# A change to a kernel

A Trainium2 kernel in raw Bass. Each change is traced through the code before it is run; then its result is given, and at the end why.

## The inputs

From the reference program:

~~~python
D_MODEL = 1024
BATCH = 1
SEQ = 256
DEPTH = 4
CHUNK = 64
QBLOCK = 128
ROPE_THETA = 10000.0
EPS = 1e-6
N_MIXERS = 3
N_A = (DEPTH + 2) // 3
N_B = (DEPTH + 1) // 3
N_C = DEPTH // 3
A_WIDTH = D_MODEL
CONV_WIDTH = 3
B_HEADS = 16
B_HEAD_DIM = 64
B_WIDTH = B_HEADS * B_HEAD_DIM
IDX_HEADS = 8
IDX_DIM = 64
IDX_ROPE_DIM = 32
TOPK_MAX = 256
B_IN_COLS = 4 * B_WIDTH + IDX_HEADS * IDX_DIM + IDX_DIM + IDX_HEADS
C_HEADS = 16
C_Q_LORA = 384
C_KV_LORA = 256
C_NOPE = 64
C_ROPE = 32
C_V = 64
C_QK = C_NOPE + C_ROPE
C_WIDTH = C_HEADS * C_V
C_IN_COLS = C_Q_LORA + C_KV_LORA + C_ROPE + C_WIDTH
DEPTH_2 = 2
N_MIXERS_2 = 2
EXPAND = 2
D_INNER = EXPAND * D_MODEL
POOL_WINDOWS = (2, 4, 8, 16)
N_POOL_GROUPS = len(POOL_WINDOWS)
POOL_GROUP_DIM = D_INNER // N_POOL_GROUPS
SB_HEADS = 16
SB_QK_DIM = 64
SB_V_DIM = D_INNER // SB_HEADS
SB_QK_WIDTH = SB_HEADS * SB_QK_DIM
Q_BLOCK = 128
RMS_EPS = 1e-6
N_POOL_LAYERS = (DEPTH_2 + 1) // 2
N_SB_LAYERS = DEPTH_2 // 2
def setup_inputs(seed=0):
    out = dict(first_inputs(seed))
    for name, value in second_inputs(seed + 1).items():
        if name != "x":
            out[name + "_2"] = value
    return out
def setup_inputs(seed=0):
    import zlib
    import numpy as np
    out = dict(_drawn_inputs(seed))
    spreads = {}
    factors = {'b_norm': 2.781,
     'b_q_norm': 8.0,
     'b_k_norm': 8.0,
     'c_norm': 8.0,
     'c_q_lat_norm': 8.0,
     'c_kv_lat_norm': 8.0,
     'c_q_norm': 8.0,
     'c_k_norm': 8.0,
     'norm_g_2': 4.042,
     'pool_scale_2': 7.192,
     'norm_f_2': 2.712}
    for name, (base, spread) in spreads.items():
        noise = np.random.default_rng([zlib.crc32(name.encode()), seed]).standard_normal(out[name].shape)
        drawn = base * np.exp(spread * noise) if base else spread * noise
        out[name] = __import__('jax').numpy.asarray(drawn.astype(out[name].dtype))
    for name, factor in factors.items():
        out[name] = (out[name] * factor).astype(out[name].dtype)
    return out
~~~

## The kernel

This version passes the check below. Parts that the changes do not touch are left out, as marked.

~~~python
from contextlib import ExitStack
import numpy as np
import concourse.bass as bass
from concourse import mybir
F32 = mybir.dt.float32
F32R = mybir.dt.float32r
I32 = mybir.dt.int32
ACT = mybir.ActivationFunctionType
ALU = mybir.AluOpType
ds = bass.ds
P = 128
D = 1024
T = 256
NK = D // P
NT = T // P
SLOT = 4096
# ... lines 17 to 22 left out
W384 = 384
# ... lines 24 to 26 left out
A0, B0, C0, A1, P0, S0, END = 0, 10, 22, 32, 42, 58, 74
# ... lines 28 to 48 left out
        self.eng, self.sem, self.n, self.reg, self.per = eng, sem, 0, None, 0
# ... lines 50 to 59 left out
def build(nc, a, out):
    ctx = ExitStack()
    with ctx:
# ... lines 63 to 65 left out
        def put(name, shape, dt=F32):
# ... lines 67 to 70 left out
        raw = [put(f"raw{i}", [P, SLOT]) for i in range(2)]
        whi = [put(f"whi{i}", [P, SLOT], F32R) for i in range(2)]
        wlo = [put(f"wlo{i}", [P, SLOT], F32R) for i in range(2)]
        xT = put("xT", [P, NK, T])
        xh_at = base[0]
        xh, xl = put("xh", [P, NK, T], F32R), put("xl", [P, NK, T], F32R)
# ... lines 77 to 97 left out
        score = at("score", [P, W384], F32, arena_at + 37 * tile_bytes)
        relu = [at(f"relu{i}", [P, W384], F32, arena_at + 37 * tile_bytes + 4 * W384 * (i + 1)) for i in range(2)]
# ... lines 100 to 107 left out
        lat_scrap = at("lat_scrap", [P, 2, 4, W384], F32, arena_at + 13 * tile_bytes)
# ... lines 109 to 121 left out
        mask = put("mask", [P, W384])
        pick = put("pick", [P, W384])
# ... lines 124 to 130 left out
        work = put("work", [P, 6, W384])
        qraw = [at("qraw0", [P, 8, 96], F32, work_at), at("qraw1", [P, 8, 96], F32, work_at + 8 * W384),
# ... lines 133 to 139 left out
        acc = ctx.enter_context(nc.psum_tensor("acc", [P, 4, 512], F32))
        aux = ctx.enter_context(nc.psum_tensor("aux", [P, 4, 512], F32))
        sems = {}
        def sem(name):
            if name not in sems:
                sems[name] = ctx.enter_context(nc.semaphore(name))
            return sems[name]
        landed = [sem("landed0"), sem("landed1")]
        hi_ready, lo_ready = sem("hi_ready"), sem("lo_ready")
        unit_done = sem("unit_done")
        block = ctx.enter_context(nc.Block())
        def acc_tile(s, n):
            return acc[:, 2 * s + n // 2, (n % 2) * T:(n % 2) * T + T]
# ... lines 153 to 168 left out
        def c_heads(n, s, g):
            return hf[:, n, s, :].rearrange("p (t g h) -> p t g h", t=NT, g=2)[:, :, g, :]
        def c_bank(e):
            return (acc[:, 0, :], acc[:, 1, :], aux[:, 2, :], aux[:, 3, :])[e % 4]
# ... lines 173 to 177 left out
        def k_square(e):
            return arena[:, 44 + e % 4, :]
# ... lines 180 to 186 stand in the diff
        def heads96(bank):
            return bank[0:96, :].rearrange("p (n t) -> p n t", n=2)
        TOKEN_UNITS = (B0, B0 + 2, B0 + 3, B0 + 4, B0 + 5)
        TOKEN_TILES = (32, 0, 8, 4, 12)
        def turned_bank(j):
            return aux[:, 2 + j % 2, :] if j < 8 else acc[:, 1, :]
# ... lines 193 to 204 left out
        for first in (A0 + 8, B0 + 10, C0 + 8, A1 + 8):
            shapes[first] = shapes[first + 1] = (4, 1024)
        for first in (P0 + 12, S0 + 12):
            for u in range(first, first + 4):
                shapes[u] = (4, 1024)
        def unit_shape(u):
            return shapes.get(u, (8, 512))
        def half_cut(u):
# ... lines 213 to 219 stand in the diff
        def free_slot(eng, u):
            eng.wait_ge(lo_ready, 2 * u - 2)
        @block.sync
        def _(sp):
# ... lines 224 to 228 left out
            def slot(u, k, c):
                return raw[u % 2][:, 0:k * c].rearrange("p (k c) -> p k c", k=k)
# ... lines 231 to 240 left out
            def conv_layer(u0, j):
                src = a["a_w_in"][j].rearrange("(k p) (s c) -> s p k c", p=P, s=4)
                quad = a["a_w_in"][j].rearrange("(k p) (s c) -> p k s c", p=P, s=4)
                def first_tile(u, k):
                    return sp.dma_start(raw[u][:, 512 * k:512 * k + 512].rearrange("p (s c) -> p s c", s=4),
                                        quad[:, k, :, P * u:P * u + P])
                def whole(dst, f, signal):
                    to = dst[:, :].rearrange("p (k c) -> p k c", k=8)
                    for s in range(4):
                        sp.dma_start(to[:, :, s * P:s * P + P], src[s][:, :, f * P:f * P + P]).then_inc(signal, 16)
                def step(b, f, guard):
                    dst = slot(b, 8, 512)
                    if guard is not None:
                        sp.wait_ge(lo_ready, guard)
# ... lines 255 to 275 left out
            for half in range(2):
                c = slice(512 * half, 512 * half + 512)
# ... lines 278 to 314 left out
        def _(act):
            me = Chain(act, sem("act_chain"))
            A = nc.scalar.activation
            def small_inputs(first):
# ... lines 319 to 321 left out
                for col, name, c in rows[:1] if first else rows[1:]:
                    act.dma_start(grow[col:col + c, 0, :], a[name].rearrange("(n c) -> n c", c=P))\
                        .then_inc(sem("a_norm_in" if first else "grow_in"), 16)
                if first:
# ... lines 326 to 334 left out
            def first_quarter(u, q):
                c = slice(1024 * q, 1024 * q + 1024)
                act.wait_ge(sem(f"first_in{q}" if u == 0 else f"second_in{q}"), 32)
                A(whi[u][:, c], raw[u][:, c], ACT.Copy).then_inc(sem("first_hi") if q % 2 == 0 else hi_ready, 1)
            def split_half(b, lo, hi, third=False):
                A(whi[b][:, lo:hi], (raw_third if third else raw[b])[:, lo:hi], ACT.Copy).then_inc(hi_ready, 1)
            def split_quarter(u, q):
                if q == 0:
                    act.wait_ge(landed[u % 2], 64 * (u // 2))
                    act.wait_ge(unit_done, u - 1)
                c = half_cut(u)[1] // 4
                ins = A(whi[u % 2][:, c * q:c * q + c], raw[u % 2][:, c * q:c * q + c], ACT.Copy)
                if q % 2:
                    ins.then_inc(hi_ready, 1)
            def split(u, part=(0, 1)):
                cut, end = half_cut(u)
                if 0 in part:
                    act.wait_ge(landed[u % 2], 64 * (u // 2))
                    if u >= 2:
                        act.wait_ge(unit_done, u - 1)
                    split_half(u % 2, 0, cut)
                if 1 in part:
                    split_half(u % 2, cut, end)
            def renorm(m, gain):
                if gain is not None:
                    for n in range(NK):
                        act.wait_ge(sem("x_ready"), 4 * m + n // 2 + 1)
                        A(xh[:, n, :], xT[:, n, :], ACT.Copy, scale=G[:, gain + n:gain + n + 1])\
# ... lines 363 to 369 left out
            def root(m, log=False):
                act.wait_ge(sem("ms_ready"), m + 1)
                if log:
                    me.link(A(rT[:, 2:4], rT[:, 0:2], ACT.Ln))
                    A(rT[:, 4:6], rT[:, 2:4], ACT.Exp, scale=-0.5).then_inc(sem("sd_ready"), 1)
                    return
                A(rT[:, 2:4], rT[:, 0:2], ACT.Sqrt).then_inc(sem("sd_ready"), 1)
# ... lines 377 to 408 left out
                    .then_inc(sem("trig_ready"), 1)
            root(0)
# ... lines 411 to 417 stand in the diff
                for j in (2 * e, 2 * e + 1):
                    if j >= 4:
                        act.wait_ge(sem("turned"), j - 3)
                    A(raw_slot(j), acc[:, 2 * (TOKEN_UNITS[e] % 2) + j % 2, :], ACT.Copy, scale=rT[:, 4 + j % 2:5 + j % 2])\
# ... lines 422 to 433 left out
                        .then_inc(sem("tok_out"), 1)
            def half_root(g):
# ... lines 436 to 442 stand in the diff
            act.wait_ge(unit_done, B0 + 2)
            A(kif[:, :], acc[0:72, 2, 0:T], ACT.Copy).then_inc(sem("ki_flat"), 1)
            split(B0 + 3, (0,))
            act.wait_ge(sem("ki_row"), 1)
            for t in range(NT):
                A(kis[:, t, 0:64], acc[:, 3, 72 * t:72 * t + 64], ACT.Copy, scale=rT[:, 4 + t:5 + t])
                A(wi[:, t, :], acc[:, 3, 72 * t + 64:72 * t + 72], ACT.Copy, scale=rT[:, 4 + t:5 + t])\
# ... lines 450 to 459 left out
            for h in range(8):
# ... lines 461 to 463 left out
                A(relu[h % 2][:, :], aux[:, h % 2, 0:W384], ACT.Relu).then_inc(sem("idx_relu"), 1)
# ... lines 465 to 477 left out
            split(B0 + 7, (0,))
            token_squares(4)
# ... lines 480 to 487 stand in the diff
                    A(v[:, t, 512 * n:512 * n + 512], acc[:, 2 * s + t, :], ACT.Copy,
                      scale=rT[:, 4 + t:5 + t]).then_inc(sem("v_ready"), 1)
            values(vB, B0 + 6, 0, 0)
            def silu(t, n, count):
                act.wait_ge(sem("z_raw"), count)
# ... lines 493 to 499 stand in the diff
                    if layer == 0 and i == 4:
                        values(vB, B0 + 8, 1, 1)
                    if layer == 0 and i == 2:
                        token_out(4)
                    if i < HEADS:
# ... lines 505 to 508 left out
                        A(L[:, P:W384], L[:, P:W384], ACT.Exp, bias=st[:, 1:2], scale=nf[:, HEADS + i:HEADS + i + 1],
                          accum_out=st[:, 3:4]).then_inc(sem("exp_ready"), 1)
                    if 2 <= i <= HEADS + 1:
# ... lines 512 to 515 left out
                        A(work[:, 2 + h % 2, :], aux[:, 2 + h % 2, 0:W384], ACT.Copy)\
                            .then_inc(sem("pt_ready"), 1)
                    if layer == 0 and i in SPARSE_SPLITS:
                        split_quarter(*SPARSE_SPLITS[i])
                    if layer == 0 and i == 11:
                        silu(28, 4, 2)
                        nc.scalar.preload_act_table_set("natural_log_exp_and_others")
                    if layer == 1 and i < 2:
# ... lines 524 to 532 stand in the diff
            split(C0 + 1)
            def latent_square(t, bank, lo, hi, n):
                A(lat_scrap[:, t, n, 0:hi - lo], acc[:, bank, lo:hi], ACT.Square, accum_out=lss[:, 2 * n + t:2 * n + t + 1])\
                    .then_inc(sem("lat_sq"), 1)
            def turn_copy(i):
                act.wait_ge(sem("head_turned"), i + 1)
                dst, gain = turn_out(i)
                A(dst, heads96(turn_bank(i)), ACT.Copy, scale=G[0:96, gain:gain + 1]).then_inc(sem("turn_out_a"), 1)
            def log_root(src, dst, wait, count, signal):
                act.wait_ge(sem(wait), count)
                me.link(A(dst, src, ACT.Ln))
                A(dst, dst, ACT.Exp, scale=-0.5).then_inc(sem(signal), 1)
# ... lines 545 to 549 left out
            root(2, log=True)
# ... lines 551 to 556 left out
            log_root(lms[:, :], lfac[:, :], "lat_ms", 1, "lat_root")
            split(C0 + 3, (0,))
            act.wait_ge(sem("lat_f"), 1)
            A(lat[:, 0, 384:640], acc[:, 0, 48:304], ACT.Copy, scale=lfac[:, 0:1])
            A(krs[:, 0, :], acc[:, 0, 304:336], ACT.Copy, scale=rT[:, 4:5])
            A(lat[:, 0, 336:384], acc[:, 0, 0:48], ACT.Copy, scale=lfac[:, 2:3])
            A(lat[:, 0, 0:336], acc[:, 2, 0:336], ACT.Copy, scale=lfac[:, 2:3]).then_inc(sem("lat_a"), 1)
# ... lines 564 to 571 left out
            nc.scalar.preload_act_table_set("natural_log_exp_and_others")
            for c in range(4):
# ... lines 574 to 587 left out
                if c == 2:
                    log_root(c_heads(0, 1, 0), c_heads(1, 1, 0), "k_ms", 1, "k_root")
            split(C0 + 5)
            for c in range(4):
                name, count = q_signal(2 * c)
                act.wait_ge(sem(name), count)
# ... lines 594 to 607 stand in the diff
                    log_root(c_heads(0, 0, 0), c_heads(1, 0, 0), "q_ms", 1, "q_root")
                    turn_copy(0)
                    turn_copy(2)
            turn_copy(4)
            log_root(c_heads(0, 0, 1), c_heads(1, 0, 1), "q_ms", 2, "q_root")
# ... lines 613 to 619 stand in the diff
            split(A1 + 1)
            root(3)
# ... lines 622 to 624 left out
            root(4)
# ... lines 626 to 646 left out
            root(5)
# ... lines 648 to 654 left out
            nc.scalar.preload_act_table_set("natural_log_exp_and_others")
            for i in range(HEADS + 1):
                if i in FILLED:
                    kind, n = FILLERS[FILLED.index(i)]
                    if kind == "v":
                        values(vS, S0 + 6 + FILLED.index(i), n, 1)
# ... lines 661 to 666 left out
                if i < 14:
                    split_quarter(S0 + 7 + i // 2, i % 2 * 2)
# ... lines 669 to 674 left out
                if i < 14:
                    split_quarter(S0 + 7 + i // 2, i % 2 * 2 + 1)
                if i - 1 in FILLED and FILLERS[FILLED.index(i - 1)][0] == "z":
                    n = FILLERS[FILLED.index(i - 1)][1]
                    silu(32 + 4 * n, 4, 9 + n)
                    nc.scalar.preload_act_table_set("natural_log_exp_and_others")
# ... lines 681 to 683 left out
            root(6)
            act.wait_ge(sem("rt_ready"), 7)
            for t in range(NT):
                act.wait_ge(sem("out_psum"), 2 * t + 1)
                A(yrow[:, t, 0:512], acc[:, 2 * t, :], ACT.Copy, scale=rT[:, 4 + t:5 + t])\
                    .then_inc(sem("row_ready"), 1)
        @block.vector
        def _(dve):
            me = Chain(dve, sem("dve_chain"))
            V = nc.vector
            TT, TS, STT = V.tensor_tensor, V.tensor_scalar, V.scalar_tensor_tensor
            def split_half(b, lo, hi, third=False):
                TT(wlo[b][:, lo:hi], (raw_third if third else raw[b])[:, lo:hi], whi[b][:, lo:hi].bitcast(F32),
                   ALU.subtract).then_inc(lo_ready, 1)
            def first_quarter(u, q):
                c = slice(1024 * q, 1024 * q + 1024)
                if q % 2 == 0:
                    dve.wait_ge(sem("first_hi"), 2 * u + q // 2 + 1)
                else:
                    dve.wait_ge(hi_ready, 2 * u + q // 2 + 1)
                TT(wlo[u][:, c], raw[u][:, c], whi[u][:, c].bitcast(F32), ALU.subtract)\
                    .then_inc(sem("first_lo") if q % 2 == 0 else lo_ready, 1)
            def split_quarter(u, q):
                if q % 2 == 0:
                    dve.wait_ge(hi_ready, 2 * u + 1 + q // 2)
                c = half_cut(u)[1] // 4
                c = slice(c * q, c * q + c)
                ins = TT(wlo[u % 2][:, c], raw[u % 2][:, c], whi[u % 2][:, c].bitcast(F32), ALU.subtract)
                if q % 2:
                    ins.then_inc(lo_ready, 1)
            def split(u, part=(0, 1)):
                cut, end = half_cut(u)
                if 0 in part:
                    dve.wait_ge(hi_ready, 2 * u + 1)
                    split_half(u % 2, 0, cut)
                if 1 in part:
                    dve.wait_ge(hi_ready, 2 * u + 2)
                    split_half(u % 2, cut, end)
            def renorm(m, gain):
                for c in range(5):
                    if c < 4:
# ... lines 725 to 731 left out
                        src = (acc[:, 2 + c, :] if c < 2 else aux[:, c - 2, :]) if m in (2, 3) else aux[:, c, :]
# ... lines 733 to 737 left out
                    if c and gain is not None:
                        dve.wait_ge(sem("x_ready"), 4 * m + c)
                        for n in (2 * c - 2, 2 * c - 1):
                            dve.wait_ge(sem("xh_ready"), 8 * m + n + 1)
                            STT(xl[:, n, :], xT[:, n, :], G[:, gain + n:gain + n + 1], xh[:, n, :].bitcast(F32),
                                ALU.mult, ALU.subtract).then_inc(sem("xl_ready"), 1)
# ... lines 744 to 759 left out
            def factor(m, square=False, spread=True, log=False):
                dve.wait_ge(sem("ssq_done"), m + 1)
                TS(rT[:, 0:2], aux[:, 0, 0:2], 1.0 / D, EPS, ALU.mult, ALU.add).then_inc(sem("ms_ready"), 1)
                dve.wait_ge(sem("ms_ready"), m + 1)
                dve.wait_ge(sem("sd_ready"), m + 1)
                if not log:
                    me.link(V.reciprocal(rT[:, 4:6], rT[:, 2:4]))
                newton(rT[:, 4:6], rT[:, 0:2], rT[:, 6:8]).then_inc(sem("rt_ready"), 1)
                if spread:
                    spread_copy(m, square)
# ... lines 770 to 777 left out
            def take(u, t, name, scale=None, s=None, space=acc):
# ... lines 779 to 787 left out
            me.link(V.tensor_copy(G[:, 0:16], acc[:, 3, 0:16]))
# ... lines 789 to 795 left out
            factor(0, square=True)
            def conv_layer(u0, j2, k):
# ... lines 798 to 801 left out
                def step(b, j, u):
# ... lines 803 to 807 left out
                    dve.wait_ge(hi_ready, u * 2 + 5)
# ... lines 809 to 814 left out
                    dve.wait_ge(hi_ready, u * 2 + 6)
# ... lines 816 to 824 left out
                me.leave(3)
            conv_layer(A0, 0, 0)
# ... lines 827 to 834 stand in the diff
                    t, n = j % 2, 16 if e == 0 else 32
                    dve.wait_ge(sem("tok_raw"), j + 1)
                    if j >= 2:
                        dve.wait_ge(sem("tok_done"), j - 1)
                    raw, turn = by_head(raw_slot(j)), by_head(turn_slot(j))
                    sin = idx_tab[:, 1, t, :] if e == 0 else qk_tab[:, 1 - e % 2, 1, t, :]
                    TT(turn[:, :, 0:n], raw[:, :, n:2 * n], over_heads(sin[:, 0:n]), ALU.mult)
                    TT(turn[:, :, n:2 * n], raw[:, :, 0:n], over_heads(sin[:, n:2 * n]), ALU.mult)\
# ... lines 843 to 876 left out
            for h in range(8):
                dve.wait_ge(sem("idx_relu"), h + 1)
                for t, (lo, hi) in enumerate(((0, P), (P, W384))):
# ... lines 880 to 898 left out
            def top64(lo, hi):
                s = score[:, lo:hi]
                me.link(STT(s, mask[:, lo:hi], HIDDEN / NEG, s, ALU.mult, ALU.add))
                for _ in range(TOPK // 8):
                    me.link(V.max(top8[:, :], s))
                    me.link(V.match_replace(s, top8[:, :], s, TAKEN))
                TS(pick[:, lo:hi], s, (HIDDEN + TAKEN) / 2, NEG, ALU.is_gt, ALU.mult).then_inc(sem("picked"), 1)
            dve.wait_ge(sem("mask_in"), 16)
            top64(0, P)
            split(B0 + 6, (0,))
# ... lines 909 to 922 stand in the diff
                dve.wait_ge(sem("z_ready"), gates)
                dve.wait_ge(sem("yl_ready"), gate_n[0])
# ... lines 925 to 927 left out
            def softmax_heads(layer, bias, z0):
                h0 = HEADS * layer
# ... lines 930 to 936 stand in the diff
                        gate(t, z0, acc[:, 0, T * (t % 2):T * (t % 2) + T], h0 + 2 * t + 2, 2 * layer + 1 + t // 4)
                    if i < HEADS:
# ... lines 939 to 942 left out
                        for n, (lo, hi) in enumerate(((0, P), (P, W384))):
# ... lines 944 to 948 left out
                    if 1 <= i <= HEADS:
                        h = i - 1
                        dve.wait_ge(sem("exp_ready"), 2 * (h0 + h) + 2)
                        L, st = logit_buf(h)
                        me.link(V.reciprocal(st[:, 2:4], st[:, 2:4]))
# ... lines 954 to 968 stand in the diff
            def turn_copy(i):
                dve.wait_ge(sem("head_turned"), i + 1)
                dst, gain = turn_out(i)
                TS(dst, heads96(turn_bank(i)), G[0:96, gain:gain + 1], None, ALU.mult).then_inc(sem("turn_out_v"), 1)
            def latent_low(n):
                gain = G_KVL + n - 3 if n >= 3 else G_QL + n
                STT(yl[:, n, :], aux_tile(n - 3) if n >= 3 else acc_tile(1, n), G[:, gain:gain + 1],
                    yh[:, n, :].bitcast(F32), ALU.mult, ALU.subtract).then_inc(sem("latl_ready"), 1)
            split(C0 + 2, (0,))
            factor(2, spread=False, log=True)
# ... lines 979 to 995 left out
            TS(lat[:, 1, 384:640], acc[:, 1, 48:304], lfac[:, 1:2], None, ALU.mult)
            TS(krs[:, 1, :], acc[:, 1, 304:336], rT[:, 5:6], None, ALU.mult)
            TS(lat[:, 1, 336:384], acc[:, 1, 0:48], lfac[:, 3:4], None, ALU.mult)
            TS(lat[:, 1, 0:336], acc[:, 3, 0:336], lfac[:, 3:4], None, ALU.mult).then_inc(sem("lat_v"), 1)
# ... lines 1000 to 1009 left out
            def k_factor(g):
                dve.wait_ge(sem("k_root"), g + 1)
                newton(c_heads(1, 1, g), c_heads(0, 1, g), c_heads(2, 1, g)).then_inc(sem("k_factor"), 1)
            def q_factor(g):
                dve.wait_ge(sem("q_root"), g + 1)
                q = c_heads(1, 0, g)
                me.link(newton(q, c_heads(0, 0, g), c_heads(2, 0, g)))
# ... lines 1017 to 1020 left out
            for c in range(4):
# ... lines 1022 to 1036 left out
                if c % 2:
                    g = c // 2
                    dve.wait_ge(sem("k_summed"), 4 * g + 4)
                    for t in range(NT):
# ... lines 1041 to 1047 stand in the diff
                h, g = 4 * (c % 2), c // 2
                V.tensor_copy(qraw[2 * g + 1][:, h:h + 4, :],
                              c_bank(9 + 2 * c)[:, 0:W384].rearrange("p (h d) -> p h d", d=96))\
# ... lines 1051 to 1055 left out
                    V.tensor_reduce(hf[:, 0, 0, HEADS * t + 4 * c:HEADS * t + 4 * c + 4],
                                    work[:, 4 + t, :].rearrange("p (h d) -> p h d", d=96), mybir.AxisListType.X, ALU.add)\
                        .then_inc(sem("q_summed"), 1)
# ... lines 1059 to 1076 stand in the diff
            factor(3, square=True)
            conv_layer(A1, 1, 1)
            gate_n[0] = 32
# ... lines 1080 to 1082 left out
            factor(4)
            mid = slice(16, 16 + T)
            def pool_y_low(g):
                dve.wait_ge(sem("yh_ready"), 32 + g + 1)
                rows = slice(4 * (g % 2), 4 * (g % 2) + 4)
                hi, lo = (yh, yl) if g < 2 else (y2h, y2l)
                TT(lo[:, rows, :], arena[:, 39:43, :], hi[:, rows, :].bitcast(F32), ALU.subtract)\
                    .then_inc(sem("yl_ready"), 1)
            for i, (kind, g) in enumerate(POOL_UNITS):
                dve.wait_ge(unit_done, P0 + i + 1)
                psum = [two(acc[:, 2 * (i % 2) + c, :]) for c in range(2)]
# ... lines 1094 to 1123 left out
            factor(5)
# ... lines 1125 to 1135 left out
            for i in range(HEADS + 3):
# ... lines 1137 to 1141 left out
                if i < HEADS:
# ... lines 1143 to 1145 left out
                    TT(work[:, i % 2, :], aux[:, i % 2, 0:W384], mask[:, :], ALU.add).then_inc(sem("zs_ready"), 1)
                if i in FILLED:
                    kind, n = FILLERS[FILLED.index(i)]
                    if kind == "z":
                        take(S0 + 6 + FILLED.index(i), 32 + 4 * n, "z_raw", s=1)
                if 1 <= i < 15:
                    split_quarter(S0 + 7 + (i - 1) // 2, (i - 1) % 2 * 2)
                if 1 <= i <= HEADS:
                    h = i - 1
                    dve.wait_ge(sem("c_psum"), h + 1)
                    TT(work[:, h % 2, :], work[:, h % 2, :], aux[:, 2 + h % 2, 0:W384], ALU.subtract)\
                        .then_inc(sem("expo_ready"), 1)
                if i >= 3:
# ... lines 1159 to 1162 left out
                    TT(ytmp[:, :], acc[:, h % 2, 0:T], arena[:, 32 + h, :], ALU.mult).then_inc(sem("y_ready"), 1)
                    gate_n[0] += 1
                if 1 <= i < 15:
                    split_quarter(S0 + 7 + (i - 1) // 2, (i - 1) % 2 * 2 + 1)
# ... lines 1167 to 1169 left out
            factor(6, spread=False)
            dve.wait_ge(sem("rt_ready"), 7)
            for t in range(NT):
                dve.wait_ge(sem("out_psum"), 2 * t + 2)
                TS(yrow[:, t, 512:1024], acc[:, 2 * t + 1, :], rT[:, 4 + t:5 + t], None, ALU.mult)\
                    .then_inc(sem("row_ready_v"), 1)
        @block.gpsimd
        def _(pool):
# ... lines 1178 to 1189 left out
            def y_low(dst, src, high):
                yl_n[0] += 1
                pool.wait_ge(sem("yh_ready"), yl_n[0])
                TT(dst, src, high.bitcast(F32), ALU.subtract).then_inc(sem("yl_ready"), 1)
            def conv_layer(k):
# ... lines 1195 to 1201 left out
                with pool.Fori(0, 8) as j:
# ... lines 1203 to 1208 left out
                    TT(yl[:, ds(j, 1), :], yA, yh[:, ds(j, 1), :].bitcast(F32), ALU.subtract)\
# ... lines 1210 to 1214 left out
            def angles(ang, k_, part_, turned):
                for s, quarter in ((0, 0.25), (1, 0.0)):
# ... lines 1217 to 1219 left out
                    me.link(TS(k_, k_, MAGIC, None, ALU.subtract))
                    src = ang
                    for part in TWO_PI:
                        me.link(TS(part_, k_, -part, None, ALU.mult))
# ... lines 1224 to 1244 left out
            for n in range(2):
                for half in range(2):
                    c, other = slice(32 * half, 32 * half + 32), slice(32 - 32 * half, 64 - 32 * half)
# ... lines 1248 to 1250 left out
            for half in range(2):
                c = slice(16 * half, 16 * half + 16)
# ... lines 1253 to 1258 left out
            for n in range(2):
                for half in range(2):
                    c, other = slice(16 * half, 16 * half + 16), slice(16 - 16 * half, 32 - 16 * half)
# ... lines 1262 to 1264 left out
            def token_rope(j):
                e, t = j // 2, j % 2
                pool.wait_ge(sem("tok_turn"), j + 1)
                raw, turn = by_head(raw_slot(j)), by_head(turn_slot(j))
                if e == 0:
                    raw, turn = raw[:, :, 0:32], turn[:, :, 0:32]
# ... lines 1271 to 1274 left out
                me.link(TT(raw, raw, over_heads(cos), ALU.mult))
                ins = TT(raw, raw, turn, ALU.add)
                if e in (2, 4):
# ... lines 1278 to 1281 left out
                    ins = TT(raw, raw, f.rearrange("p (h d) -> p h d", d=1).broadcast_to([P, 8, 64]), ALU.mult)
                ins.then_inc(sem("tok_done"), 1)
            for j in range(10):
                token_rope(j)
            def y_parts(hi, lo):
# ... lines 1287 to 1297 stand in the diff
            sin = c_tab[:, 1, 1, :, :]
            TT(krt[:, :, 0:16], krs[:, :, 16:32], sin[:, :, 0:16], ALU.mult)
# ... lines 1300 to 1302 left out
            for g in range(2):
                pool.wait_ge(sem("k_factor"), g + 1)
                for t in range(NT):
                    k, f = kfull[2 * g + t], c_heads(1, 1, g)[:, t, :].rearrange("p (h d) -> p h d", d=1)
# ... lines 1307 to 1309 left out
            for g in range(2):
                for t in range(NT):
# ... lines 1312 to 1314 left out
                    TT(qturn[:, :, 0:16], q[:, :, 16:32], over_heads(sin[:, 0:16]), ALU.mult)
                    me.link(TT(qturn[:, :, 16:32], q[:, :, 0:16], over_heads(sin[:, 16:32]), ALU.mult))
# ... lines 1317 to 1323 stand in the diff
            for i in range(3):
                ins = nc.gpsimd.memset(pad[i][:, :, 0:16], 0.0)
            ins.then_inc(sem("pad_clear"), 1)
            mid = slice(16, 16 + T)
            pool.wait_ge(sem("pad_clear"), 1)
            for g in range(4):
# ... lines 1330 to 1340 left out
                TT(pad[2][:, :, mid], pad[src][:, :, mid], pad[0][:, :, mid], ALU.subtract).then_inc(sem("pooled"), 1)
                pool.wait_ge(sem("ph_ready"), g + 1)
                TT(pl[:, :, :], pad[2][:, :, mid], ph[:, :, :].bitcast(F32), ALU.subtract).then_inc(sem("pl_ready"), 1)
# ... lines 1344 to 1352 left out
        def _(pe):
# ... lines 1354 to 1359 left out
            def w_view(u, k, c):
                return (whi[u % 2][:, 0:k * c].rearrange("p (k c) -> p k c", k=k),
                        wlo[u % 2][:, 0:k * c].rearrange("p (k c) -> p k c", k=k))
            def unit(u, tiles, h, l, before=None, k0=0, first=True, part=None):
                K, C = unit_shape(u)
                wh, wl = w_view(u, K, C)
                ka, kn = part or (0, K)
                for k in range(ka, ka + kn):
                    if u < 2 and k % 4 == 0:
                        pe.wait_ge(sem("first_lo"), 2 * u + k // 4 + 1)
                    if u < 2 and k % 4 == 2:
                        pe.wait_ge(lo_ready, 2 * u + k // 4 + 1)
                    if u >= 2 and k == 0:
                        pe.wait_ge(lo_ready, 2 * u + 1)
                    if u >= 2 and k == (K + 1) // 2:
                        pe.wait_ge(lo_ready, 2 * u + 2)
                    if before:
                        before(k)
                    for n, (o, c, m) in enumerate(tiles):
                        ins = three(o, wh[:, k, c:c + m], wl[:, k, c:c + m], h[:, k0 + k, :], l[:, k0 + k, :],
                                    first and k == 0 and n % 2 == 0)
                if ka + kn == K:
                    ins.then_inc(unit_done, 1)
            def in_tiles(s):
                return [(acc_tile(s, n), P * n, P) for n in range(4)]
# ... lines 1385 to 1401 left out
            def spread_late(m):
                def before(k):
                    if k == 4:
                        spread(m)
                return before
            def spread(m):
# ... lines 1408 to 1411 left out
            def out_unit(u, k0, h, l, wait, first):
                unit(u, [(aux_tile(n), P * n, P) for n in range(NK)], h, l, wait, k0=k0, first=first)
            def last_out_unit(u, k0, h, l, before):
                wh, wl = w_view(u, 4, 1024)
                pe.wait_ge(lo_ready, 2 * u + 2)
                before()
                for n in range(NK):
                    c = slice(P * n, P * n + P)
# ... lines 1420 to 1444 left out
            def conv_layer(u0, m, k, y0):
                unit(u0, in_tiles(0), xh, xl, x_wait(m))
# ... lines 1447 to 1449 left out
                with pe.Fori(1, 4) as i:
                    for b in range(2):
                        pe.wait_ge(sem("acc_free"), i * 2 + (8 * k + b - 1))
                        for kt in range(8):
                            if kt in (0, 4):
                                pe.wait_ge(lo_ready, i * 4 + (2 * (u0 + b) + 1 + kt // 4))
# ... lines 1456 to 1462 left out
            def token_unit(u, before=None, part=(0, 8)):
                k_, c_ = unit_shape(u)
                wh, wl = w_view(u, k_, c_)
                for k in range(part[0], part[0] + part[1]):
                    if k in (0, 4):
                        pe.wait_ge(lo_ready, 2 * u + 1 + k // 4)
# ... lines 1469 to 1474 left out
                if sum(part) == 8:
# ... lines 1476 to 1485 left out
            def spread_at(m, at):
                def before(k):
                    if k == at:
                        spread(m)
# ... lines 1490 to 1492 left out
            unit(B0 + 1, [(acc[0:72, 2, 0:T], 0, 72)], xh, xl)
            def taken(name, count):
                pe.wait_ge(sem(name), count)
            def ki_rows(k):
                if k == 2:
                    spread(1)
                if k == 4:
                    taken("ki_flat", 1)
                    for t in range(NT):
                        ins = nc.tensor.transpose(acc[:, 3, 72 * t:72 * t + 72], kif[:, t * P:t * P + P],
# ... lines 1503 to 1512 left out
            def index_scores(h):
# ... lines 1514 to 1518 left out
                t, rows = 32 + h // 2, slice(64 * (h % 2), 64 * (h % 2) + 64)
                o = aux[:, h % 2, :]
                mm(o[:, 0:P], arena[rows, t, 0:P], arena[rows, 36, 0:P], True)
                mm(o[:, P:W384], arena[rows, t, P:T], arena[rows, 36, :], True).then_inc(sem("idx_s"), 1)
# ... lines 1523 to 1538 left out
            unit(B0 + 7, in_tiles(1), xh, xl, turn_at({4: 3}))
            def v_unit(u, s, k0=0, kn=8):
                wh, wl = w_view(u, 8, 512)
                for k in range(k0, k0 + kn):
                    if k in (0, 4):
                        pe.wait_ge(lo_ready, 2 * u + 1 + k // 4)
                    for t in range(NT):
                        tok = slice(t * P, t * P + P)
                        ins = three(acc[:, 2 * s + t, :], xh[:, k, tok], xl[:, k, tok], wh[:, k, :],
# ... lines 1548 to 1550 left out
            def sparse_filler(f):
# ... lines 1552 to 1555 left out
                if 6 <= f < 10:
                    if f == 6:
                        taken("v_ready", 4)
                    unit(B0 + 9, in_tiles(1), xh, xl, part=(2 * (f - 6), 2))
                if f in (12, 13, 15, 16):
                    if f == 12:
                        taken("z_raw", 2)
                    attention_out(B0 + 10, 8, (12, 13, 15, 16).index(f), 0)
            def attention_out(u, y0, k, half):
                wh, wl = w_view(u, 4, 1024)
                if k % 2 == 0:
                    pe.wait_ge(lo_ready, 2 * u + 1 + k // 2)
                pe.wait_ge(sem("yl_ready"), y0 + k + 1)
                for n in range(4):
                    c = slice(512 * half + P * n, 512 * half + P * n + P)
                    ins = three(attention_tile(4 * half + n), wh[:, k, c], wl[:, k, c], yh[:, k, :], yl[:, k, :],
                                k == 0 and n % 2 == 0)
                if k == 3 and half == 1:
                    ins.then_inc(unit_done, 1)
            def attention_tile(n):
                return acc_tile(1, n) if n < 4 else aux_tile(n - 4)
            def mla_filler(f):
# ... lines 1578 to 1597 stand in the diff
                    for t in range(NT):
                        ins = nc.tensor.transpose(o[0:96, T * n + t * P:T * n + t * P + P], src[t][:, 2 * (i % 4) + n, :], ident)
                ins.then_inc(sem("head_turned"), 1)
            def paired_heads(layer, q, k, v, filler):
                h0 = HEADS * layer
                for j in range(HEADS // 2 + 2):
                    if j < HEADS // 2:
                        if j:
                            pe.wait_ge(sem("logits"), h0 + 2 * j)
                        if layer == 0 and j == 4:
                            taken("tok_out", 10)
                        if layer == 1:
                            taken("turn_out_v" if j % 2 else "turn_out_a", (8 + j) // 2 + 1)
                            if j == 0:
                                taken("turn_out_v", 5)
                        for i in (2 * j, 2 * j + 1):
                            mm(aux[:, i % 2, 0:P], q(i)[:, 0:P], k(i)[:, 0:P], True)
                        for i in (2 * j, 2 * j + 1):
                            mm(aux[:, i % 2, P:W384], q(i)[:, P:T], k(i), True).then_inc(sem("s_psum"), 1)
                    if j >= 2:
                        t = j - 2
                        pe.wait_ge(sem("pt_ready"), h0 + 2 * t + 2)
                        if t:
# ... lines 1621 to 1626 stand in the diff
                                ins = mm(o[:, c:T], v[:, n, 64 * h:64 * h + 64], work[:, 2 + h % 2, p], n == 0)
                                if n:
                                    ins.then_inc(sem("pv_done"), 1)
                    filler(2 * j)
                    if layer == 0 and j == 1:
# ... lines 1632 to 1643 left out
            def attention_last_out(u, y0):
                for k in range(4):
                    attention_out(u, y0, k, 1)
                wh, wl = w_view(u + 1, 4, 1024)
                pe.wait_ge(lo_ready, 2 * u + 4)
                pe.wait_ge(sem("yl_ready"), y0 + 8)
                for n in range(NK):
                    c = slice(P * n, P * n + P)
# ... lines 1652 to 1664 left out
            def latent_turns(k):
                if k == 2:
                    spread(2)
# ... lines 1668 to 1678 left out
            unit(C0 + 2, [(aux_tile(4 + n), P * n, P) for n in range(4)], xh, xl, latent_turns)
            def latent_event(e, u, n0, kn, c, width):
                wh, wl = w_view(u, *unit_shape(u))
                tok = slice(e % 2 * P, e % 2 * P + P)
                for k in range(kn):
                    if c == 0 and e % 2 == 0 and k in (0, (kn + 1) // 2):
                        pe.wait_ge(lo_ready, 2 * u + 1 + (k > 0))
# ... lines 1686 to 1697 left out
            for e in range(8):
                if e < 4:
                    taken("kv_out_v" if e % 2 else "kv_out_a", e // 2 + 3)
                else:
                    taken("q_out_v" if e % 2 else "q_out_a", e // 2 - 1)
                u, c = ((C0 + 4, 0), (C0 + 4, 384), (C0 + 5, 0), (C0 + 6, 0))[e // 2]
                ins = latent_event(8 + e, u, 0, 3, c, W384)
# ... lines 1705 to 1722 left out
            for i, (kind, g) in enumerate(POOL_UNITS):
# ... lines 1724 to 1729 left out
                unit(P0 + i, in_tiles(i % 2), *((ph, pl) if kind == "mix" else (xh, xl)),
# ... lines 1731 to 1738 left out
            unit(S0, in_tiles(0), xh, xl, x_wait(5))
# ... lines 1740 to 1750 left out
            for i in range(HEADS + 2):
                if i < HEADS:
# ... lines 1753 to 1756 left out
                    mm(o[:, T:W384], kh[:, P:T], qh[:, P:T], True).then_inc(sem("z_psum"), 1)
                if 1 <= i <= HEADS:
# ... lines 1759 to 1765 left out
                    mm(o[:, T:W384], tri, sp[:, T:W384], False).then_inc(sem("c_psum"), 1)
# ... lines 1767 to 1775 left out
                if i >= 2:
# ... lines 1777 to 1785 left out
                    mm(o[:, P:T], vS[:, 1, P * h:P * h + P], w[:, T:W384], False).then_inc(sem("sb_pv"), 1)
# ... lines 1787 to 1821 left out
~~~

## The check

Each version is built for the chip and then run in the instruction-level simulator with its race detector on. The run must end, and the outputs must be finite and agree with the reference within bounds. A version can fail by a data race, a semaphore race, a deadlock, NaN or inf, wrong values, a read of memory that it has not written, or a refusal by the build. The simulator fills memory that was never written with NaN and refuses most reads of bytes that still belong to an earlier tile.

## Change 1, to the kernel above

~~~diff
--- before.py
+++ after.py
@@ -180,7 +180,7 @@
         def turn_bank(i):
             if i < 12:
                 return (aux[:, 0, :], aux[:, 1, :], acc[:, 2, :], acc[:, 3, :])[i % 4]
-            return (acc[:, 1, :], acc[:, 2, :], acc[:, 3, :], acc[:, 1, :])[i - 12]
+            return (acc[:, 1, :], acc[:, 2, :], acc[:, 3, :], acc[:, 0, :])[i - 12]
         def turn_out(i):
             t = 16 + 2 * i if i < 8 else 2 * (i - 8)
             return arena[0:96, t:t + 2, :], (G_CK if i < 8 else G_CQ)
@@ -213,7 +213,7 @@
             k, c = unit_shape(u)
             return (k + 1) // 2 * c, k * c
         SPARSE_SPLITS = {first + q: (u, q) for first, u in ((2, B0 + 9), (8, B0 + 10), (12, B0 + 11)) for q in range(4)}
-        MLA_SPLITS = {first + q: (u, q) for first, u in ((2, C0 + 8), (11, C0 + 9)) for q in range(4)}
+        MLA_SPLITS = {first + q: (u, q) for first, u in ((0, C0 + 7), (4, C0 + 8), (11, C0 + 9)) for q in range(4)}
         FILLERS = (("v", 1), ("z", 1), ("z", 2), ("v", 2), ("z", 3), ("v", 3))
         FILL = [(f, 4 * half, 4) for f in range(6) for half in range(2)]
         FILLED = (2, 4, 6, 8, 10, 12)
@@ -411,7 +411,6 @@
             conv_layer(A0, 0)
             renorm(1, G_B)
             split(B0 + 1)
-            root(1)
             nc.scalar.preload_act_table_set("natural_log_exp_and_others")
             def token_raw(e):
                 act.wait_ge(unit_done, TOKEN_UNITS[e] + 1)
@@ -436,7 +435,9 @@
                 act.wait_ge(sem("hmB_ready"), g + 1)
                 me.link(A(half_heads(1, g), half_heads(0, g), ACT.Ln))
                 A(half_heads(1, g), half_heads(1, g), ACT.Exp, scale=-0.5).then_inc(sem("hrB_ready"), 1)
-            split(B0 + 2, (0,))
+            split_quarter(B0 + 2, 0)
+            root(1, log=True)
+            split_quarter(B0 + 2, 1)
             act.wait_ge(sem("rt_ready"), 2)
             token_raw(0)
             split(B0 + 2, (1,))
@@ -480,8 +481,9 @@
             token_out(2)
             split(B0 + 7, (1,))
             half_root(1)
+            split(B0 + 8, (0,))
             token_out(3)
-            split(B0 + 8)
+            split(B0 + 8, (1,))
             def values(v, u, n, s):
                 act.wait_ge(unit_done, u + 1)
                 for t in range(NT):
@@ -493,7 +495,6 @@
                 A(arena[:, t:t + n, :], arena[:, t:t + n, :], ACT.Silu).then_inc(sem("z_ready"), 1)
             silu(24, 4, 1)
             def softmax_heads(layer):
-                nc.scalar.preload_act_table_set("natural_log_exp_and_others")
                 h0 = HEADS * layer
                 y_count[0] += 8
                 for i in range(HEADS + 2):
@@ -524,9 +525,10 @@
                         turn_copy(12 + 2 * i)
                     if layer == 1 and i in MLA_SPLITS:
                         split_quarter(*MLA_SPLITS[i])
-                    if layer == 1 and i == 11:
+                    if layer == 1 and i == 10:
                         silu(44, 4, 4)
                         nc.scalar.preload_act_table_set("natural_log_exp_and_others")
+            nc.scalar.preload_act_table_set("natural_log_exp_and_others")
             softmax_heads(0)
             split(C0)
             renorm(2, G_C)
@@ -594,14 +596,14 @@
                 h, g = 4 * (c % 2), c // 2
                 src = c_bank(8 + 2 * c)[:, 0:W384].rearrange("p (h d) -> p h d", d=96)
                 A(qraw[2 * g][:, h:h + 4, :], src, ACT.Copy).then_inc(sem("q_out_a"), 1)
+                if c == 0:
+                    log_root(c_heads(0, 1, 1), c_heads(1, 1, 1), "k_ms", 2, "k_root")
                 for t in range(NT):
                     act.wait_ge(sem("q_out_v" if t else "q_out_a"), c + 1)
                     if c:
                         act.wait_ge(sem("q_summed"), 2 * c - 1 + t)
                     A(work[:, 4 + t, :].rearrange("p (h d) -> p h d", d=96), qraw[2 * g + t][:, h:h + 4, :], ACT.Square)\
                         .then_inc(sem("q_squared"), 1)
-                if c == 0:
-                    log_root(c_heads(0, 1, 1), c_heads(1, 1, 1), "k_ms", 2, "k_root")
                 if c == 1:
                     split(C0 + 6)
                 if c == 2:
@@ -613,7 +615,6 @@
             turn_copy(6)
             turn_copy(8)
             turn_copy(10)
-            split(C0 + 7)
             softmax_heads(1)
             split(A1)
             renorm(3, G_A + 8)
@@ -827,8 +828,9 @@
             split(A0 + 10)
             renorm(1, G_B)
             split(B0 + 1)
-            factor(1, spread=False)
-            split(B0 + 2, (0,))
+            factor(1, spread=False, log=True)
+            split_quarter(B0 + 2, 0)
+            split_quarter(B0 + 2, 1)
             dve.wait_ge(sem("tab_ready"), 12)
             def token_turn(e):
                 for j in (2 * e, 2 * e + 1):
@@ -909,14 +911,15 @@
             token_turn(3)
             token_sums(3)
             split(B0 + 6, (1,))
-            top64(P, W384)
             split(B0 + 7, (0,))
             token_turn(4)
             token_sums(4)
             half_mean(1)
             split(B0 + 7, (1,))
             half_factor(1)
-            split(B0 + 8)
+            split(B0 + 8, (0,))
+            top64(P, W384)
+            split(B0 + 8, (1,))
             take(B0 + 7, 24, "z_raw")
             def gate(t, z0, o, n, gates):
                 dve.wait_ge(sem("pv_done"), n)
@@ -930,7 +933,7 @@
                 for i in range(HEADS + 4):
                     if layer == 0 and i == 10:
                         take(B0 + 9, 28, "z_raw")
-                    if layer == 1 and i == 10:
+                    if layer == 1 and i == 9:
                         take(C0 + 7, 44, "z_raw")
                     if i >= 5 and i % 2:
                         t = (i - 5) // 2
@@ -954,15 +957,20 @@
                         for n, (lo, hi) in enumerate(((0, P), (P, W384))):
                             ins = TS(L[:, lo:hi], L[:, lo:hi], st[:, 2 + n:3 + n], None, ALU.mult)
                         ins.then_inc(sem("p_ready"), 1)
-                    if layer == 0 and i - 2 in SPARSE_SPLITS:
+                    if layer == 0 and i == 10:
+                        dve.wait_ge(lo_ready, 2 * (B0 + 9) + 2)
+                    if layer == 0 and 8 <= i - 2 < 14:
                         split_quarter(*SPARSE_SPLITS[i - 2])
                     if layer == 1 and i < 2:
                         turn_copy(13 + 2 * i)
                     if layer == 1 and i == 1:
                         q_factor(1)
-                    if layer == 1 and i - 2 in MLA_SPLITS:
+                    if layer == 1 and i == 6:
+                        dve.wait_ge(lo_ready, 2 * (C0 + 7) + 2)
+                    if layer == 1 and i - 2 in MLA_SPLITS and 4 <= i - 2 < 13:
                         split_quarter(*MLA_SPLITS[i - 2])
             softmax_heads(0, pick, 24)
+            dve.wait_ge(lo_ready, 2 * (B0 + 11) + 2)
             split(C0)
             renorm(2, G_C)
             split(C0 + 1)
@@ -1041,7 +1049,6 @@
                         ins = TS(c_heads(0, 1, g)[:, t, :], c_heads(0, 1, g)[:, t, :], 1 / 96, krc[:, t:t + 1],
                                  ALU.mult, ALU.add)
                     ins.then_inc(sem("k_ms"), 1)
-            split(C0 + 5)
             for c in range(4):
                 name, count = q_signal(2 * c + 1)
                 dve.wait_ge(sem(name), count)
@@ -1059,18 +1066,16 @@
                 if c % 2:
                     dve.wait_ge(sem("q_summed"), 4 * g + 4)
                     TS(c_heads(0, 0, g), c_heads(0, 0, g), 1 / 96, EPS, ALU.mult, ALU.add).then_inc(sem("q_ms"), 1)
-                if c == 1:
-                    split(C0 + 6)
+                if c < 2:
+                    split(C0 + 5 + c)
                 if c == 2:
                     turn_copy(1)
                     turn_copy(3)
+            for i in range(5, 13, 2):
+                turn_copy(i)
             q_factor(0)
-            turn_copy(5)
-            turn_copy(7)
-            turn_copy(9)
-            turn_copy(11)
-            split(C0 + 7)
             softmax_heads(1, mask, 40)
+            dve.wait_ge(lo_ready, 2 * (C0 + 9) + 2)
             split(A1)
             renorm(3, G_A + 8)
             split(A1 + 1)
@@ -1287,11 +1292,20 @@
                 pool.wait_ge(sem("y_ready"), yl_n[0] + 1)
                 nc.gpsimd.tensor_copy(hi, ytmp[:, :]).then_inc(sem("yh_ready"), 1)
                 y_low(lo, ytmp[:, :], hi)
-            def attention_low():
+            def weights_low(u, q, signal):
+                c = slice(1024 * q, 1024 * q + 1024)
+                pool.wait_ge(hi_ready, 2 * u + 1 + q // 2)
+                TT(wlo[u % 2][:, c], raw[u % 2][:, c], whi[u % 2][:, c].bitcast(F32), ALU.subtract).then_inc(signal, 1)
+            def attention_low(z, u):
+                pool.wait_ge(lo_ready, 2 * z)
+                for q in range(4):
+                    weights_low(z, q, lo_ready if q % 2 else sem("low_quarter"))
                 for t in range(NK):
                     y_parts(yh[:, t, :], yl[:, t, :])
+                    if t in (4, 5):
+                        weights_low(u, t - 2, lo_ready if t == 5 else sem("low_quarter"))
             pool.wait_ge(sem("turned"), 10)
-            attention_low()
+            attention_low(B0 + 9, B0 + 11)
             token_squares(2)
             pool.wait_ge(sem("lat_a"), 1)
             pool.wait_ge(sem("lat_v"), 1)
@@ -1317,7 +1331,7 @@
                     me.link(TT(q, q, over_heads(cos), ALU.mult))
                     TT(q, q, qturn[:, :, :], ALU.add).then_inc(sem("q_done"), 1)
                     pool.wait_ge(sem("q_done"), 2 * g + t + 1)
-            attention_low()
+            attention_low(C0 + 7, C0 + 9)
             token_squares(3)
             conv_layer(1)
             token_squares(4)
@@ -1578,20 +1592,20 @@
                 if f < 2:
                     turn_heads(12 + 2 * f)
                     turn_heads(13 + 2 * f)
-                if f in (5, 6, 8, 9):
-                    if f == 5:
+                if f in (3, 5, 6, 8):
+                    if f == 3:
                         taken("turn_out_v", 7)
                         taken("turn_out_a", 8)
-                    unit(C0 + 7, in_tiles(1), xh, xl, part=(2 * (5, 6, 8, 9).index(f), 2))
-                if f in (12, 13, 15, 16):
-                    if f == 12:
+                    unit(C0 + 7, in_tiles(1), xh, xl, part=(2 * (3, 5, 6, 8).index(f), 2))
+                if f in (11, 12, 14, 16):
+                    if f == 11:
                         taken("z_raw", 4)
-                    attention_out(C0 + 8, 16, (12, 13, 15, 16).index(f), 0)
+                    attention_out(C0 + 8, 16, (11, 12, 14, 16).index(f), 0)
             def turn_heads(i):
                 if 4 <= i < 12:
                     taken("turn_out_v" if i % 2 else "turn_out_a", (i - 4) // 2 + 1)
                 elif i > 12:
-                    taken(*((), ("turn_out_a", 6), ("turn_out_v", 6), ("turn_out_a", 7))[i - 12])
+                    taken(*(("turn_out_a", 6), ("turn_out_v", 6), ("q_out_a", 3))[i - 13])
                 g = i % 8 // 4
                 o, src = turn_bank(i), (kfull if i < 8 else qraw)[2 * g:2 * g + 2]
                 for n in range(2):
@@ -1621,6 +1635,8 @@
                             pe.wait_ge(sem("y_ready"), 8 + 8 * layer + t)
                         if layer == 0 and t in (0, 4):
                             taken("v_ready", 2 + t // 2)
+                        if layer == 1 and t == 0:
+                            taken("turn_out_v", 8)
                         for n, (c, p) in enumerate(((0, slice(0, T)), (P, slice(T, W384)))):
                             for h in (2 * t, 2 * t + 1):
                                 o = acc[64 * (h % 2):64 * (h % 2) + 64, 0, T * (t % 2):T * (t % 2) + T]
~~~

### Trace

1. Hunks in order.
- `turn_bank(15)`: `acc[:,1]` becomes `acc[:,0]`.
- `MLA_SPLITS` gains C0+7 at keys 0..3, C0+8 moves to 4..7, and C0+9 keeps 11..14.
- ACT: `root(1)` becomes log and moves behind quarter 0 of B0+2. B0+8 is split around `token_out(3)`. The table preload leaves `softmax_heads`. Silu(44) moves to i=10. The k root of c=0 moves up. `split(C0+7)` goes.
- DVE: log factor 1; `top64(P, W384)` between halves of B0+8; z take at i=9; fewer quarters; new `lo_ready` waits; C0+5 split moved; `q_factor(0)` after the turn copies; `split(C0+7)` goes.
- Pool: `weights_low` writes `wlo`, incrementing `lo_ready` and the new `low_quarter`.
- PE: fillers earlier; new waits in `turn_heads` and before the first layer-1 PV.

2. Does bank 0 suit turn 15? `c_bank(e)` uses `acc[:,0]` for e = 8 and 12 in the q phase. ACT reads them at c=0 and c=2 by `c_bank(8 + 2 * c)`, and c=2 brings `q_out_a` to 3. PE takes `("q_out_a", 3)` at index 15-13=2, so the bank is drained. The next writer is PV at t=0, into `acc[..., 0, ...]`. It takes `turn_out_v` 8, and the odd copies 1,3,...,15 make 15 the eighth. Turn 13 (acc 2) takes `turn_out_a` 6, which is copy 10; turn 14 (acc 3) takes `turn_out_v` 6, which is copy 11. All match.

3. C0+7 now starts at f=3 into acc banks 2 and 3. Their last users are turns 13 and 14, closed by `turn_out_v` 7 and `turn_out_a` 8. Copies 13 and 14 run at DVE i=0 and ACT i=1, and both need only fillers 0 and 1, which precede f=3.

4. Who makes the low part of C0+7 (u=29)? The ACT keys 0..3 wait on `unit_done` 28, so C0+5, the slot's former user, is finished. Pool waits `lo_ready` 58, then `hi_ready` 59 for q0,q1 and 60 for q2,q3, and raises `lo_ready` to 59 and 60. Slices of 1024 times q match `half_cut` = (2048, 4096). PE at f=3 needs 59, from ACT i=0,1, which need no PE work past j=0. At f=6 it needs 60, from ACT i=3; scores 2,3 are issued at j=1, before filler 3. No cycle appears in the printed lines.

5. Could DVE increments mix with Pool's? DVE waits `lo_ready` 60 at i=6, before C0+8 q0 (key 4, i=6). In layer 0 it waits 40 at i=10, before key 8. Pool in turn waits 2z, so DVE's earlier units are all counted. These pairs are ordered.

6. The last units are shared. For B0+11 (u=21) DVE does q0,q1 at i=14,15 and Pool does q2,q3 after t=4 and t=5. Pool q3 waits gate 5 (DVE i=15, early) and `hi_ready` 44 (ACT i=15). Neither follows DVE's q1, late in i=15. So 43 can be reached by either increment. Does anything wait for 43? `attention_last_out` waits `2 * u + 4` with u=B0+10, so 44; `free_slot` waits even values (42 for C0, 44 for C0+1); DVE after the loop waits 44. Each needs both increments. Value 42 is settled earlier, as B0+10 q3 is DVE i=13 and gate 5 is i=15. For C0+9 the waits are even too: DVE q1 at i=14, waits at 62 and 64, with C0+8 q3 at i=9. No printed wait can be met by the wrong one.

7. Can Pool block the gates? At t=4 it waits for ACT's final quarter (i=15, layer 0). Gate 5 waits only the `yl_ready` of t=4, issued before that. ACT i=15 needs logits 15, which follow gate 5. Gate 6 is at i=17. No loop. In layer 1 ACT is through at i=14.

8. Slot reuse: B0+11's raw load waits `lo_ready` 40, i.e. Pool's read of B0+9 is finished. ACT overwrites `whi` after `unit_done` 20, so PE has finished B0+9. Pool's `wlo` write inherits this through `hi_ready`. q0's write precedes q1's increment on the same Pool queue. Both touch the same core-to-partition split, and an instruction completes only once all cores are done (the Trainium skill's GPSIMD Engine Reference), and a core reaches N+1 only after its share of N. Operands are SBUF only, so their memory is legal for Pool.

9. Is `q_factor(0)` after `turn_copy(9)` a deadlock? It would be if q rotation awaited it. The printed Pool q loop multiplies by cos and adds the turn, with no factor multiply; the softmax scales by `nf[:, HEADS + i...]`. Also `q_factor(1)` already runs at softmax i=1. The three lines at 1312 are left out, but the shape suggests the factor goes to `nf`, so the turns need not wait. It stays ahead of softmax use.

10. Log root 1: `root(log=True)` writes Ln to `rT[2:4]`, Exp to `rT[4:6]`, then `sd_ready`; `factor(log=True)` skips the reciprocal and refines `rT[4:6]`. Both sides changed. ACT now awaits `unit_done` 11 (B0) first; raw for B0+2 needs only `lo_ready` 22. DVE split B0+1 earlier. Nothing printed makes B0 need factor 1. DVE's q0 waits `hi_ready` 25, given by ACT q1 after the root.

11. B0+8 first half on ACT awaits `unit_done` 17, B0+6 finished; `turn_at({4: 3})` lies in B0+7, later. ACT `token_out(3)` follows. DVE order matches. Late `top64` keeps `score` at tiles 37 to 38.5 live; token tiles 0..15 and 32.., z at 24.. do not touch it. The place of `vB` is left out.

12. C0+5 on DVE after c=0: c=0 uses events 8,9, unit C0+4. ACT c=0 root needs `k_ms` 2, set before the loop. C0+6 at c=1 follows events 10,11, still C0+4. Fine.

13. z: C0+7 ends at f=8 (j=4), the take is at DVE i=9, and PE j=5 waits logits 10 after it. f=11 takes `z_raw` 4. Silu at ACT i=10 precedes gate 4 at i=13. C0+8 halves finish at DVE i=7 and 9; f=11 and 14 need them. No cycle.

14. Weighing: no certain fault was found. The riskiest access is the split of B0+11 and C0+9 between DVE and Pool on `lo_ready`, closed by `pe.wait_ge(lo_ready, 2 * u + 4)`. A stricter race detector or hidden lines (1312, 1408) remain as risk, with a semaphore race the likeliest failure. The forecast is a pass.

Verdict before the run: it passes the check (chance of passing: 74 in 100).

### Result

The version failed with a data race.

~~~text
RaceCondition: Single-core race (core 0)
READ(pick_108) without proper synchronization with prior op WRITE(pick_108) which is DVE instruction #237, but this READ is only synchronized with DVE instructions through #236.
Prior Instruction I-2293 : DVE TensorScalarPtr wait:S[dve_chain]>=80 out=[dt.float32@pick_108_set+128:[[384, 128], [1, 256]]] in=[dt.float32@score_80_set+128:[[384, 128], [1, 256]], -200000000000000000000000000000000000000, -1000000000000000000000000000000] op0=AluOpType.is_gt reverse0=False op1=AluOpType.mult reverse1=False apply_transpose=False is_tensor_scalar_addr=False is_scalar_tensor_tensor=False is_tensor_tensor_scan=False negate_second_output=False  update:S[picked]++1
Current Instruction I-2301 : DVE TENSOR_TENSOR_REDUCE_ADD_MIN out=[dt.float32@work_115_set+128:[[2304, 128], [1, 256]], dt.float32@stat_114_set+1:[[16, 128], [1, 1]]] in=[dt.float32@aux_set+128:[[2048, 128], [1, 256]], dt.float32@pick_108_set+128:[[384, 128], [1, 256]], 300000000000000000000000000000000000000, -1] isa_opcode=174 verify=True op_name=TENSOR_TENSOR_REDUCE_ADD_MIN rd1_en=True subdim=0 shape=CustomDveShape.TTSS imm2=0.0 row=1 perf_max=0 stateful=False 
~~~

## Trying a fix

The message says that a DVE reduce, I-2301, reads `pick_108`, 256 wide from column 128, while DVE is synchronized only through #236. The unsynchronized writer is #237, the `is_gt` `TS` that ends `top64(P, W384)`. That `TS` waits on `dve_chain` 80, which covers what precedes it, but raises only `picked`, and no printed line waits on `picked`. Before the change `half_mean(1)` and `half_factor(1)` stood after this `top64`; likely their chain waits covered the write by accident. Moving `top64(P, W384)` behind `split(B0 + 8, (0,))` leaves only a split half and `take(B0 + 7, 24, "z_raw")` before the softmax, and neither waits on a later DVE completion. The repair must supply that wait. `top64` runs twice, so the count is 2. Before `softmax_heads(0, pick, 24)` it guards every reader and keeps the new order.

~~~diff
--- before.py
+++ after.py
@@ -970,4 +970,5 @@
                     if layer == 1 and i - 2 in MLA_SPLITS and 4 <= i - 2 < 13:
                         split_quarter(*MLA_SPLITS[i - 2])
+            dve.wait_ge(sem("picked"), 2)
             softmax_heads(0, pick, 24)
             dve.wait_ge(lo_ready, 2 * (B0 + 11) + 2)
~~~

The two `top64` calls raise `picked` to exactly 2, and both precede the wait in DVE's own order, so it closes the read of `pick` and cannot deadlock. The first half of `pick` is covered too. The remaining risk is a fault hidden behind this one: the shared `lo_ready` increments of Pool and DVE, and the moved layer 1 fillers, have not all been exercised. The printed waits for those look complete, so a pass is more likely than not. Chance of passing: 80 in 100.

The patched version passed the check.

The patched version passed the check and was not run on a chip. The pass confirms that waiting for `picked` 2 cures the fault and that the changed `lo_ready` waits hold in the simulator. It does not prove which left-out lines protected `pick` before: that the chain waits of the half norm did so is a guess. That no wait between the write and the read covers the write, those of `take` included, is shown by the message, which counts the read as synchronized only through #236. Nothing of the change is given up.

## Why change 1 failed

The deciding rule, borne out by both runs, is that queue order alone does not order a DVE write before a DVE read: the reader needs a wait that covers the write's completion, or an explicit drain between the two. The `me.link` calls in `top64` reach only the match_replace.

Formerly, likely, the round trip through ACT's `half_root` (`hmB_ready`, then `hrB_ready`) covered `pick` too.

On the chip harm is unlikely: the Trainium skill's VectorE page measured one intervening DVE op removing such stale reads.

The trace in hindsight. Step 11 went wrong. It met the moved line and closed it with "Late `top64` keeps `score` at tiles 37 to 38.5 live", checking only where `score` lies. It never asked who reads `pick`, the block's output, nor which wait separates that write from the read.

The printed code shows the question: `softmax_heads(0, pick, 24)` hands `pick` to DVE itself, and `top64` ends in an unlinked `TS` whose semaphore no printed line awaits.

Step 14 therefore named the wrong riskiest access: the `lo_ready` sharing it feared is not what the message reports, and the patched version keeps it and passes. The deciding counts in steps 2 and 6 hold.

To carry over. When a block moves on the Vector engine, find the next reader of each buffer the block writes, on the same engine too, and name the wait that now covers its last write.
